# A change to a kernel

A Trainium2 kernel in raw Bass for eight cores. Each change is traced through the code before it is run; then its result is given, and at the end why.

## The inputs

From the reference program:

~~~python
D_MODEL = 4096
BATCH = 1
SEQ = 256
DEPTH = 2
CHUNK = 64
N_META = 16
EPS = 1e-6
NEG_INF = -1e30
A_HEADS = 32
A_KV_HEADS = 4
HEAD_DIM = 64
A_WIDTH = A_HEADS * HEAD_DIM
KV_WIDTH = A_KV_HEADS * HEAD_DIM
WINDOW = 128
WINDOW_CHUNKS = WINDOW // CHUNK
POOL_WINDOWS = (2, 4, 8, 16)
B_GROUPS = len(POOL_WINDOWS)
B_WIDTH = D_MODEL - A_WIDTH
B_GROUP_WIDTH = B_WIDTH // B_GROUPS
C_WIDTH = D_MODEL
CONV_WIDTH = 31
REL_BUCKETS = 32
REL_MAX_DIST = 128
N_EVEN = (DEPTH + 1) // 2
N_ODD = DEPTH // 2
AB_IN = A_WIDTH + 2 * KV_WIDTH + A_WIDTH + B_WIDTH + B_WIDTH
AB_SPLITS = (A_WIDTH, A_WIDTH + KV_WIDTH, A_WIDTH + 2 * KV_WIDTH,
             2 * A_WIDTH + 2 * KV_WIDTH, 2 * A_WIDTH + 2 * KV_WIDTH + B_WIDTH)
C_IN = 3 * C_WIDTH
kernel_name = "hybrid_swa_pool_conformer_trunk"
_drawn_inputs = setup_inputs
def setup_inputs(seed: int = 0) -> dict:
    key = jax.random.key(seed)
    ks = jax.random.split(key, 20)
    f32 = jnp.float32
    nrm = lambda k, shape, s: jax.random.normal(k, shape, f32) * s
    return {
        "x": nrm(ks[0], (BATCH, SEQ, D_MODEL), 1.0),
        "meta_tokens": nrm(ks[1], (N_META, D_MODEL), 1.0),
        "norm_g": 1.0 + nrm(ks[2], (DEPTH, D_MODEL), 0.02),
        "final_norm_g": 1.0 + nrm(ks[3], (D_MODEL,), 0.02),
        "rel_bias": nrm(ks[4], (REL_BUCKETS, A_HEADS), 0.5),
        "w_in_ab": nrm(ks[5], (N_EVEN, D_MODEL, AB_IN), D_MODEL ** -0.5),
        "attn_sinks": nrm(ks[6], (N_EVEN, A_HEADS), 0.5),
        "w_pool": nrm(ks[7], (N_EVEN, B_GROUPS, B_GROUP_WIDTH, B_GROUP_WIDTH), B_GROUP_WIDTH ** -0.5),
        "pool_scale": 1.0 + nrm(ks[8], (N_EVEN, B_WIDTH), 0.05),
        "w_out_ab": nrm(ks[9], (N_EVEN, A_WIDTH + B_WIDTH, D_MODEL), (A_WIDTH + B_WIDTH) ** -0.5),
        "w_in_c": nrm(ks[10], (N_ODD, D_MODEL, C_IN), D_MODEL ** -0.5),
        "dw_w": nrm(ks[11], (N_ODD, CONV_WIDTH, C_WIDTH), CONV_WIDTH ** -0.5),
        "dw_b": nrm(ks[12], (N_ODD, C_WIDTH), 0.02),
        "ln_g": 1.0 + nrm(ks[13], (N_ODD, C_WIDTH), 0.02),
        "ln_b": nrm(ks[14], (N_ODD, C_WIDTH), 0.02),
        "w_out_c": nrm(ks[15], (N_ODD, C_WIDTH, D_MODEL), C_WIDTH ** -0.5),
    }
def setup_inputs(seed=0):
    import zlib
    import numpy as np
    out = dict(_drawn_inputs(seed))
    spreads = {}
    factors = {'norm_g': 3.877,
     'final_norm_g': 8.048,
     'attn_sinks': 64.0,
     'pool_scale': 3.112,
     'dw_b': 4.754,
     'ln_g': 38.569,
     'ln_b': 37.122}
    for name, (base, spread) in spreads.items():
        noise = np.random.default_rng([zlib.crc32(name.encode()), seed]).standard_normal(out[name].shape)
        drawn = base * np.exp(spread * noise) if base else spread * noise
        out[name] = __import__('jax').numpy.asarray(drawn.astype(out[name].dtype))
    for name, factor in factors.items():
        out[name] = (out[name] * factor).astype(out[name].dtype)
    return out
~~~

## The kernel

This version passes the check below. Parts that the changes do not touch are left out, as marked.

~~~python
from contextlib import ExitStack
import math
import numpy as np
import concourse.bass as bass
from concourse import mybir
F32 = mybir.dt.float32
ALU = mybir.AluOpType
ACT = mybir.ActivationFunctionType
AX = mybir.AxisListType
P = 128
D = 4096
KB = D // P
META, SEQ, CHUNK = 16, 256, 64
HEADS, KV, HD = 32, 4, 64
SCALE = HD ** -0.5
TAPS = 31
POOL_W = (2, 4, 8, 16)
EPS = 1e-6
NEG = -1e30
CORES = 8
WORKERS = CORES // 2
NEW = SEQ // WORKERS
HOLD = 53
TG = 32
GROUPS = 3
OWN = GROUPS * TG
LEAD = 16
BAND = 3 * CHUNK
KEYS = BAND + META
OWN_AT = BAND - OWN
HN0 = OWN_AT - LEAD
HN = LEAD + OWN
SUMS = KEYS + GROUPS + 2
ROUNDS = 2 * GROUPS
HEADS_R = 4
PAIRS = 5
MORE = 5
ROW = 2
CH = 2048
STRIP = 512
STRIPS = CH // STRIP
UNITS = {"q": (1, 32), "kv": (1, 8), "ga": (1, 32), "gb": (1, 32), "u": (1, 32), "pool": (1, 4), "out0": (2, 32),
         "vg": (4, 32), "gc": (2, 32), "out1": (2, 32)}
STAGES = (("q", 0), ("ga", 0), ("gb", 0), ("u", 0), ("out0", 0), ("out0", 1), ("gc", 0),
          ("vg", 0), ("vg", 1), ("vg", 2), ("vg", 3), ("gc", 1), ("out1", 0), ("out1", 1))
NCH = {name: n for name, (_, n) in UNITS.items()}
CHUNKS = sum(k * n for k, n in UNITS.values())
POOL_AFTER = ("out0", 0, 7)
X_PARTS = ((0, 1), (1, 3)) + tuple((4 * g, 4) for g in range(1, 8))
X_BEFORE = {0: (0,), 1: (1,), 2: (2,), **{5 * g - 3 - (5 * g - 3) % 2: (g + 1,) for g in range(2, 8)}}
KV_AFTER = {("q", 0, 4 * j + 3): j for j in range(UNITS["kv"][1])}
COLS = {}
NCOL = 0
for _n, _k in (("g0", KB), ("mask", GROUPS * KEYS), ("inv", len(POOL_W) * OWN), ("sink", 2 * HEADS_R), ("g1", KB),
               ("lng", KB), ("lnb", KB), ("dwb", KB), ("pscale", KB // 2), ("dww", KB * TAPS)):
    COLS[_n] = NCOL
    NCOL += _k
EARLY = COLS["mask"]
MATS = ("ident", "same")
def streamed():
    order = []
    for name, k in STAGES:
        for j in range(NCH[name]):
            order.append((name, k, j))
            if (name, k, j) in KV_AFTER:
                order.append(("kv", 0, KV_AFTER[name, k, j]))
            if (name, k, j) == POOL_AFTER:
                order.extend(("pool", 0, i) for i in range(NCH["pool"]))
    return order
PLACE = {chunk: c for c, chunk in enumerate(streamed())}
def place(name, k, j):
    return PLACE[name, k, j]
def end(name, k):
    return place(name, k, NCH[name] - 1) + 1
POOL_FROM = place("gb", 0, 20)
ATTENDED = place("gb", 0, 22)
def loads():
    room = [[(0, CHUNKS)] for _ in range(PAIRS)] + [
        [(end("kv", 0), CHUNKS)],
        [(end("ga", 0), CHUNKS)],
        [(ATTENDED, CHUNKS)],
        [(end("kv", 0), end("pool", 0))],
        [(end("kv", 0), POOL_FROM), (end("pool", 0), end("gc", 0))]]
    free = [0] * len(room)
    out, slot, after = [], {}, {}
    c = 0
    while c < CHUNKS:
        open_ = {p: min(max(free[p], a) for a, b in spans if c + ROW <= b)
                 for p, spans in enumerate(room) if any(c + ROW <= b for _, b in spans)}
        pair = min(open_, key=lambda p: (open_[p], p))
        pairs = (pair,)
        n = ROW * len(pairs)
        after[c] = max(open_[p] for p in pairs)
        slot.update({c + i: ROW * pairs[0] + i for i in range(n)})
        out.extend([(c, 1), (c + 1, 1)] if c in (0, CHUNKS - 2) else [(c, n)])
        c += n
        for p in pairs:
            free[p] = c
    return out, slot, after
TRANSFERS, SLOT, USED_BEFORE = loads()
LANDED = {}
_count = [0] * ROW * (PAIRS + MORE)
for _c, _n in TRANSFERS:
    _count[SLOT[_c]] += 16
    LANDED.update({_c + _i: (SLOT[_c], _count[SLOT[_c]]) for _i in range(_n)})
def build(nc, works_in, wstream, xt, cols_in, bias_in, rows_in, mats_in, gf_in, out):
    with ExitStack() as ctx:
        def sb(name, shape):
            return ctx.enter_context(nc.sbuf_tensor(name, shape, F32))
        def sem(name):
            return ctx.enter_context(nc.semaphore(name))
        raw = sb("raw", [P, ROW * PAIRS, CH])
        cols = sb("cols", [P, NCOL])
        mats = sb("mats", [P, len(MATS), P])
        ones = sb("ones", [P, P])
        own_store = sb("own", [P, KB * HN])
# ... lines 117 to 129 left out
        def carver(store, size):
            at = 0
            def carve(n, start=None):
                nonlocal at
                at = (at if start is None else start) + n
                assert at <= size
                return store[:, at - n:at]
            return carve
        work = carver(sb("work", [P, 4 * KB * OWN]), 4 * KB * OWN)
        xT = work(KB * KEYS, 0).rearrange("p (k t) -> p k t", k=KB)
        sq = work(2 * 4 * KEYS).rearrange("p (s k t) -> p s k t", s=2, k=4)
        sq_sum = work(len(X_PARTS) * KEYS).rearrange("p (g t) -> p g t", g=len(X_PARTS))
        sq_all = work(2 * P)
        hp = work(2 * 4 * 4 * OWN, 4 * 2 * STRIP).rearrange("p (i f k t) -> p i f k t", i=2, f=4, k=4)
# ... lines 144 to 149 left out
        ycT = work(KB * NEW).rearrange("p (k t) -> p k t", k=KB)
        more_w = work(ROW * CH, 4 * 2 * STRIP + 2 * CH)
        more_h = work(ROW * CH, 0)
        more_p = work(ROW * CH)
        attn = carver(sb("attn", [P, 13952]), 13952)
        half = HEADS_R * KEYS
# ... lines 156 to 172 left out
        def bias_of(r, n):
            rows, first = (bias_first, 0) if r < 4 else (bias_last, 4)
            return rows[:, HEADS_R * (r - first):HEADS_R * (r - first + n), :]
        yT = attn(KB * OWN, 0).rearrange("p (k t) -> p k t", k=KB)
        yb = attn(GROUPS * STRIP).rearrange("p (g c) -> p g c", g=GROUPS)
        more_a = attn(2 * ROW * CH)
        junk = attn(STRIP)
        part = attn(4 * NEW).rearrange("p (i t) -> p i t", i=4)
# ... lines 181 to 186 left out
        sqc = [half.rearrange("p (k t) -> p k t", k=KB // 2)
               for half in (prod_store[:, 0:KB // 2 * NEW], attn(KB // 2 * NEW, 0))]
        rooms = [(0, raw[:, :, :].rearrange("p n w -> p (n w)")), (ROW * PAIRS, more_w), (ROW * (PAIRS + 1), more_a),
                 (ROW * (PAIRS + 3), more_h), (ROW * (PAIRS + 4), more_p)]
        def block_of(c, at, n):
            first, room = [r for r in rooms if r[0] <= SLOT[c]][-1]
            i = CH * (SLOT[c] - first) + at
            return room[:, i:i + n]
        ps = ctx.enter_context(nc.psum_tensor("ps", [P, 8, STRIP], F32))
        def col(name, i=0, n=1):
            return cols[:, COLS[name] + i:COLS[name] + i + n]
        def mat(name):
            return mats[:, MATS.index(name), :]
        def blocks(name, k0, n, t):
            return col(name, k0, n).unsqueeze(2).broadcast_to([P, n, t])
        raw_full = [sem(f"raw_full{s}") for s in range(ROW * (PAIRS + MORE))]
        chunks_used = sem("chunks_used")
        x_loaded = [sem(f"x_loaded{g}") for g in range(len(X_PARTS))]
        gain_in = sem("gain_loaded")
        cols_in_s = sem("columns_loaded")
        mats_in_s = sem("matrices_loaded")
# ... lines 208 to 220 left out
        hn_ready = sem("own_normalised")
        pooled = sem("pooled")
        q_copied = sem("q_copied")
        q_turned = sem("q_turned")
        qT_ready = sem("qT_ready")
        kT_ready = sem("kT_ready")
        vT_copied = sem("values_copied")
        v_turned = sem("values_turned")
        v_ready = sem("v_ready")
        s_done = sem("scores_done")
        s_out = sem("scores_out")
        nm_ready = sem("neg_max_ready")
        sd_ready = sem("sink_diff_ready")
        exp_done = sem("exp_done")
        p_turned = sem("probs_turned")
        pt_ready = sem("probs_t_ready")
        pv_done = sem("pv_done")
        ya_out = sem("attention_out")
        gate_a = sem("gate_a_ready")
        gate_b = sem("gate_b_ready")
        ya_ready = sem("ya_ready")
        yaT_ready = sem("yaT_ready")
        d_copied = sem("pooled_u_copied")
        d_turned = sem("pooled_u_turned")
        dT_ready = sem("pooled_u_t_ready")
        yb_ready = sem("yb_ready")
        ybT_ready = sem("ybT_ready")
        h_ready = sem("h_ready")
        h_squared = sem("h_squared")
        h1T_ready = sem("h1T_ready")
        rms1_mm = sem("rms1_summed")
        rms1_out = sem("rms1_added")
        rstd1_ready = sem("rstd1_ready")
        sig_done = sem("glu_sigmoid_ready")
        u_ready = sem("glu_ready")
        uT_ready = sem("glu_t_ready")
        conv_done = sem("conv_done")
        ln_mean_mm = sem("ln_mean_summed")
        parts_added = sem("ln_parts_added")
        centred = sem("ln_centred")
        squares_added = sem("ln_squares_added")
        ln_squared = sem("ln_squared")
        ln_var_mm = sem("ln_var_summed")
        ln_scaled = sem("ln_scaled")
        ln_silu = sem("ln_silu_ready")
        gate_c = sem("gate_c_ready")
        cT_ready = sem("gate_c_t_ready")
        yc_ready = sem("yc_ready")
        h2_squared = sem("h2_squared")
        h2_gained = sem("final_gain_applied")
        rms2_mm = sem("rms2_summed")
        rstd2_ready = sem("rstd2_ready")
        out_ready = [sem(f"out_ready{n}") for n in range(2)]
        out_done = sem("out_stored")
        dve_step = sem("dve_step")
        held = sem("held")
        block = ctx.enter_context(nc.Block())
        @block.sync
        def _(sp):
            with sp.If(sp.value_load(works_in, min_val=0, max_val=1) == 1):
                for c, n in TRANSFERS:
                    for part_ in X_BEFORE.get(c, ()):
                        k0, kn = X_PARTS[part_]
                        sp.dma_start(xT[:, k0:k0 + kn, :], xt[:, k0:k0 + kn, :]).then_inc(x_loaded[part_], 16)
                    if USED_BEFORE.get(c):
                        if SLOT[c] // ROW in (PAIRS, PAIRS + 3, PAIRS + 4):
                            sp.wait_ge(hn_ready, 4)
                        if SLOT[c] // ROW == PAIRS + 1:
                            sp.wait_ge(s_out, 4)
                        if SLOT[c] // ROW == PAIRS + 2:
                            sp.wait_ge(yaT_ready, GROUPS)
                        sp.wait_ge(chunks_used, USED_BEFORE[c])
                    sp.dma_start(block_of(c, 0, n * CH), wstream[:, c:c + n, :].rearrange("p n w -> p (n w)"))\
                        .then_inc(raw_full[SLOT[c]], 16)
                for g in range(2):
                    sp.wait_ge(out_ready[0], g + 1)
                    sp.dma_start(out[:, 0, g, :], o[:, 0, g, :]).then_inc(out_done, 16)
                sp.wait_ge(out_done, 64)
        @block.gpsimd
        def _(pool):
            with pool.If(pool.value_load(works_in, min_val=0, max_val=1) == 1):
                nc.gpsimd.memset(ones[:, :], 1.0).then_inc(ones_set, 1)
                nc.gpsimd.memset(sq_all[:, KEYS:], 1.0).then_inc(ones_set, 1)
                pool.wait_ge(bias_in_s, 32)
                pool.wait_ge(cols_in_s, 16)
                for g in range(GROUPS):
                    rows = bias_of(2 * g, 2)
                    nc.gpsimd.tensor_tensor(rows, rows,
                                            col("mask", KEYS * g, KEYS).unsqueeze(1).broadcast_to([P, 8, KEYS]),
                                            ALU.add).then_inc(bias_ready, 1)
        @block.tensor
        def _(pe):
            with pe.If(pe.value_load(works_in, min_val=0, max_val=1) == 1):
                def landed(c):
                    slot, count = LANDED[c]
                    pe.wait_ge(raw_full[slot], count)
                def unit(name, k, bank, stationary, groups, free=(), late=(), hooks=(), ready=(), onto=None):
                    hooks, ready = dict(hooks), dict(ready)
                    for j in range(NCH[name]):
                        for task in hooks.get(j, ()):
                            task()
                        if j == 0:
                            for s, n in free:
                                pe.wait_ge(s, n)
                            if onto is not None:
                                for i, g in enumerate(groups):
                                    nc.tensor.matmul(ps[:, bank + i, :], mat("ident"), onto(g), start=True, stop=False)
                        if j in ready:
                            pe.wait_ge(*ready[j])
                        c = place(name, k, j)
                        landed(c)
                        for i, g in enumerate(groups):
                            if j == 0 and i in late:
                                pe.wait_ge(*late[i])
                            for s in range(STRIPS):
                                mm = nc.tensor.matmul(ps[TG * s:TG * s + TG, bank + i, :], stationary(j, s, g),
                                                      block_of(c, STRIP * s, STRIP),
                                                      start=j == 0 and onto is None, stop=j == NCH[name] - 1)
                        mm.then_inc(chunks_used, 1)
                def own_x(kb, s, g):
                    return xT[:, kb, OWN_AT + TG * g:OWN_AT + TG * g + TG]
                def own(kb, s, g):
                    return hown[:, kb, LEAD + TG * g:LEAD + TG * g + TG]
                def input_sums():
                    pe.wait_ge(ones_set, 2)
                    pe.wait_ge(sq_total, 1)
                    nc.tensor.matmul(ps[:, 3, 0:KEYS], ones[:, :], sq_all[:, 0:KEYS], start=True, stop=True)
                    for g in range(GROUPS):
                        for s in range(STRIPS):
                            at = OWN_AT + TG * g
                            nc.tensor.matmul(ps[TG * s:TG * s + TG, 3, KEYS + g:KEYS + g + 1], sq_all[:, at:at + TG],
                                             ones[:, 0:1], start=True, stop=True)
                    for i in range(2):
# ... lines 354 to 357 left out
                def keys_values(j):
                    def task():
                        c = place("kv", 0, j)
                        landed(c)
                        for kb in range(4 * j, 4 * j + 4):
                            for b, bank in enumerate((6, 7, 4, 5)):
                                mm = nc.tensor.matmul(ps[:, bank, 0:KEYS], block_of(c, STRIP * (kb % 4) + P * b, P),
                                                      xT[:, kb, :], start=kb == 0, stop=kb == KB - 1)
                        mm.then_inc(chunks_used, 1)
                    return task
                def values_turn():
                    pe.wait_ge(vT_copied, 2)
                    pe.wait_ge(qT_ready, 2)
                    for b in range(2):
                        nc.tensor.transpose(ps[:, 7, P * b:P * b + P], vT[:, b, 0:P], mat("ident"))
                        tr = nc.tensor.transpose(ps[0:KEYS - P, 7, KV * HD + P * b:KV * HD + P * b + P],
                                                 vT[:, b, P:KEYS], mat("ident"))
                    tr.then_inc(v_turned, 1)
                def turn(bank, src, done, *waits):
                    def task():
                        for s, n in waits:
                            pe.wait_ge(s, n)
                        for b in range(4):
                            tr = nc.tensor.transpose(ps[:, bank, P * b:P * b + P], src[:, P * b:P * b + P],
                                                     mat("ident"))
                        tr.then_inc(done, 1)
                    return task
# ... lines 385 to 400 left out
                def probs_turn(r):
                    def task():
                        pe.wait_ge(exp_done, r + 1)
                        for e in range(HEADS_R):
                            nc.tensor.transpose(ps[:, 6, P * e:P * e + P], lg[:, e, 0:P], mat("ident"))
                            tr = nc.tensor.transpose(ps[0:KEYS - P, 7, P * e:P * e + P], lg[:, e, P:KEYS],
                                                     mat("ident"))
                        tr.then_inc(p_turned, 1)
                    return task
                def weighted_values(r):
                    def task():
                        pe.wait_ge(pt_ready, r + 1)
                        for e in range(HEADS_R):
                            par, b = e // 2, e % 2
                            for s in range(STRIPS):
                                out_ = ps[TG * s:TG * s + TG, 6, HD * (2 * b + par):HD * (2 * b + par) + HD]
                                lhs = slice(P * e + TG * s, P * e + TG * s + TG)
                                kv = slice(HD * s, HD * s + HD)
                                nc.tensor.matmul(out_, pt[:, 0, lhs], v[:, 0, kv], start=True, stop=False)
                                mm = nc.tensor.matmul(out_, pt[0:KEYS - P, 1, lhs], v[0:KEYS - P, 1, kv],
                                                      start=False, stop=True)
                        mm.then_inc(pv_done, 1)
                    return task
                def pool_products():
                    pe.wait_ge(dT_ready, GROUPS)
                    for j in range(NCH["pool"]):
                        c = place("pool", 0, j)
                        landed(c)
                        for g in range(GROUPS):
                            for s in range(STRIPS):
                                mm = nc.tensor.matmul(ps[TG * s:TG * s + TG, 3 + g, :], dT[:, g, j, TG * s:TG * s + TG],
                                                      block_of(c, STRIP * s, STRIP),
                                                      start=j == 0, stop=j == NCH["pool"] - 1)
                        mm.then_inc(chunks_used, 1)
                def hidden_sums():
                    pe.wait_ge(h_squared, 2 * GROUPS)
                    for n in range(2):
                        mm = nc.tensor.matmul(ps[:, 6, 0:GROUPS], mat("same"), ssq[:, n, :], start=n == 0, stop=n == 1)
                    mm.then_inc(rms1_mm, 1)
                def token_sums(parts, bank, done, *waits):
                    def task():
                        for s, n in waits:
                            pe.wait_ge(s, n)
                        for i, src in enumerate(parts):
                            mm = nc.tensor.matmul(ps[:, bank, 0:NEW], ones[:, :], src, start=i == 0,
                                                  stop=i == len(parts) - 1)
                        mm.then_inc(done, 1)
                    return task
                every = tuple(range(GROUPS))
                unit("q", 0, 0, own_x, every, ready={k0: (xg_ready, g + 1) for g, (k0, _) in enumerate(X_PARTS)},
                     hooks={**{4 * g + 4: [keys_values(g)] for g in range(7)}, 30: [input_sums]})
                keys_values(7)()
                pe.wait_ge(mats_in_s, 16)
                unit("ga", 0, 3, own, every, free=((var_ready, 1),), late={1: (vT_copied, 1), 2: (vT_copied, 2)},
                     ready={8 * i: (hn_ready, i + 1) for i in range(4)}, hooks={
                    2: [turn(6, q[:, 0, :], q_turned, (q_copied, 1), (kT_ready, 1))],
                    3: [turn(7, q[:, 1, :], q_turned, (q_copied, 2))],
                    5: [values_turn],
                    6: [turn(6, q[:, 2, :], q_turned, (q_copied, 3), (qT_ready, 1))],
                    9: [scores(0)], 12: [probs_turn(0)], 14: [weighted_values(0)],
                    16: [scores(1)], 19: [probs_turn(1)], 21: [weighted_values(1)],
                    23: [scores(2)], 26: [probs_turn(2)], 28: [weighted_values(2)], 30: [scores(3)]})
                unit("gb", 0, 0, own, every, free=((q_copied, 3),), hooks={
                    2: [probs_turn(3)], 4: [weighted_values(3)],
                    6: [scores(4)], 9: [probs_turn(4)], 11: [weighted_values(4)],
                    13: [scores(5)], 16: [probs_turn(5)], 18: [weighted_values(5)]})
                unit("u", 0, 3, lambda kb, s, g: hp[:, kb // 4 % 2, s, kb % 4, TG * g:TG * g + TG], every,
                     free=((gate_a, 3),), ready={4 * i: (pooled, i + 1) for i in range(8)})
                unit("out0", 0, 0, lambda kb, s, g: yT[:, kb, TG * g:TG * g + TG], every, free=((gate_b, 3),),
                     ready={0: (yaT_ready, 3), 16: (ybT_ready, 3)}, hooks={
                    2: [turn(6, d[:, 0, :], d_turned, (d_copied, 1))],
                    3: [turn(7, d[:, 1, :], d_turned, (d_copied, 2))],
                    5: [turn(6, d[:, 2, :], d_turned, (d_copied, 3), (dT_ready, 1))],
                    8: [pool_products]})
                unit("out0", 1, 3, lambda kb, s, g: yT[:, kb, TG * g:TG * g + TG], every, free=((yb_ready, 3),))
                def h1(kb, s, g):
                    return h1T[:, kb, TG * g:TG * g + TG]
                unit("gc", 0, 0, h1, every[1:], free=((h_ready, 3),), ready={0: (h1T_ready, 3), 16: (h1T_ready, 6)},
                     hooks={16: [hidden_sums]})
                unit("vg", 0, 3, h1, every, free=((h_ready, 6),))
                unit("vg", 1, 0, h1, every, free=((gate_c, 2),))
                unit("vg", 2, 3, h1, every, free=((u_ready, 3),))
                unit("vg", 3, 0, h1, every, free=((u_ready, 6),))
                unit("gc", 1, 3, h1, every[1:], free=((u_ready, 9),), hooks={
                    22: [token_sums([part[:, i, :] for i in range(4)], 7, ln_mean_mm, (parts_added, 4))],
                    25: [token_sums([part[:, i, :] for i in range(2)], 6, ln_var_mm, (squares_added, 2),
                                    (rms1_out, 1))]})
                def yc(kb, s, g):
                    return ycT[:, kb, TG * (g - 1):TG * g]
                unit("out1", 0, 0, yc, every[1:], free=((u_ready, 12),), onto=lambda g: h[:, g, 0, :],
                     ready={0: (yc_ready, 1), 16: (yc_ready, 2)})
                def first_sums():
                    pe.wait_ge(h2_squared, 2)
                    pe.wait_ge(centred, 1)
                    nc.tensor.matmul(ps[:, 7, 0:2], mat("same"), ss2[:, 0, :], start=True, stop=False)
                unit("out1", 1, 3, yc, every[1:], free=((gate_c, 4),), onto=lambda g: h[:, g, 1, :],
                     hooks={6: [first_sums]})
                pe.wait_ge(h2_squared, 4)
                nc.tensor.matmul(ps[:, 7, 0:2], mat("same"), ss2[:, 1, :], start=False, stop=True).then_inc(rms2_mm, 1)
        @block.vector
        def _(dve):
            works = dve.value_load(works_in, min_val=0, max_val=1)
            with dve.If(works == 0):
                idle = raw[0:1, :, :]
                nc.vector.memset(idle, 0.0).then_inc(held, 1)
                for i in range(HOLD):
                    dve.wait_ge(held, i + 1)
                    nc.vector.tensor_tensor(idle, idle, idle, ALU.mult).then_inc(held, 1)
                dve.wait_ge(held, HOLD + 1)
            with dve.If(works == 1):
                steps = 0
                def after(ins):
                    nonlocal steps
                    steps += 1
                    ins.then_inc(dve_step, 1)
                    return steps
                def variance(src, r):
                    nc.vector.tensor_scalar(r[:, 0, :], src, 1.0 / D, EPS, ALU.mult, ALU.add).then_inc(var_ready, 1)
                def inverse_root(k, r):
                    var, t, root = r[:, 0, :], r[:, 1, :], r[:, 2, :]
                    dve.wait_ge(root_ready, k)
                    n = after(nc.vector.reciprocal(root, root))
                    dve.wait_ge(dve_step, n)
                    n = after(nc.vector.tensor_tensor(t, root, root, ALU.mult))
                    dve.wait_ge(dve_step, n)
                    n = after(nc.vector.scalar_tensor_tensor(t, t, -0.5, var, ALU.mult, ALU.mult))
                    dve.wait_ge(dve_step, n)
                    return nc.vector.scalar_tensor_tensor(root, t, 1.5, root, ALU.add, ALU.mult)
                def pool_tokens(i):
                    k0 = 4 * i
                    if i == 0:
                        dve.wait_ge(chunks_used, POOL_FROM)
                    if i >= 2:
                        dve.wait_ge(pooled, i)
                        dve.wait_ge(chunks_used, place("u", 0, k0 - 5) + 1)
                    src = hown[:, k0:k0 + 4, :]
                    a, w = src, 1
                    for f in range(4):
                        while w < POOL_W[f]:
                            b = pb if a is pa else pa
                            n = after(nc.vector.tensor_tensor(b[:, :, 2 * w - 1:], a[:, :, 2 * w - 1:],
                                                              a[:, :, w - 1:HN - w], ALU.add))
                            dve.wait_ge(dve_step, n)
                            a, w = b, 2 * w
                        inv = col("inv", OWN * f, OWN).unsqueeze(1).broadcast_to([P, 4, OWN])
                        dst = hp[:, i % 2, f, :, :]
                        n = after(nc.vector.tensor_tensor(dst, a[:, :, LEAD:], inv, ALU.mult))
                        dve.wait_ge(dve_step, n)
                        ins = nc.vector.tensor_tensor(dst, dst, src[:, :, LEAD:], ALU.subtract)
                    ins.then_inc(pooled, 1)
                def softmax_max(r):
                    def two(x):
                        return x.rearrange("p (a b) -> p a b", a=2)
                    sink = col("sink", HEADS_R * (r % 2), HEADS_R)
                    dve.wait_ge(s_done, r + 1)
                    nc.vector.scalar_tensor_tensor(
                        lg.rearrange("p (a b) k -> p a (b k)", a=2), ps[:, 6:8, 0:2 * KEYS], SCALE,
                        bias_of(r, 1).rearrange("p (a b) k -> p a (b k)", a=2),
                        ALU.mult, ALU.add).then_inc(s_out, 1)
                    dve.wait_ge(s_out, r + 1)
                    i = after(nc.vector.tensor_reduce(mx, lg, AX.X, ALU.max))
                    dve.wait_ge(dve_step, i)
                    i = after(nc.vector.tensor_tensor(mx, mx, sink, ALU.max))
                    dve.wait_ge(dve_step, i)
                    nc.vector.tensor_scalar(nm, mx, -1.0, None, ALU.mult).then_inc(nm_ready, 1)
                    dve.wait_ge(nm_ready, r + 1)
                    nc.vector.tensor_tensor(sd, nm, sink, ALU.add).then_inc(sd_ready, 1)
                def softmax_sum(r):
                    dve.wait_ge(exp_done, r + 1)
                    i = after(nc.vector.tensor_tensor(tot, sm, es, ALU.add))
                    dve.wait_ge(dve_step, i)
                    return after(nc.vector.reciprocal(rec, tot))
                def attention_out(r, i):
                    dve.wait_ge(pv_done, r + 1)
                    dve.wait_ge(dve_step, i)
                    at = 256 * (r % 2)
                    nc.vector.tensor_tensor(
                        ya[:, r // 2, at:at + 256].rearrange("p (b a c) -> p b a c", b=2, a=2),
                        ps[:, 6, 0:256].rearrange("p (b a c) -> p b a c", b=2, a=2),
                        rec.rearrange("p (a b) -> p b a", a=2).unsqueeze(3).broadcast_to([P, 2, 2, HD]),
                        ALU.mult).then_inc(ya_out, 1)
                def group(x, k0, g, n=16):
                    return x[:, k0:k0 + n, TG * g:TG * g + TG]
                def turned(dst, src):
                    return nc.vector.transpose(dst, src.rearrange("p (b c) -> p b c", c=TG))
                dve.wait_ge(gain_in, 16)
                for g, (k0, n) in enumerate(X_PARTS):
                    dve.wait_ge(sq_ready, g + 1)
                    k = slice(k0, k0 + n)
                    nc.vector.tensor_tensor(xT[:, k, :], xT[:, k, :], blocks("g0", k0, n, KEYS), ALU.mult)\
                        .then_inc(xg_ready, 1)
                    nc.vector.tensor_reduce(sq_sum[:, g, :], sq[:, g % 2, 0:n, :].rearrange("p k t -> p t k"), AX.X,
                                            ALU.add).then_inc(sq_added, 1)
                dve.wait_ge(sq_added, len(X_PARTS))
                nc.vector.tensor_reduce(sq_all[:, 0:KEYS], sq_sum.rearrange("p g t -> p t g"), AX.X, ALU.add)\
                    .then_inc(sq_total, 1)
# ... lines 597 to 600 left out
                nc.vector.tensor_copy(rcol[:, :], root0[:, 2, KEYS:SUMS]).then_inc(rstd0_ready, 1)
                dve.wait_ge(xg_ready, len(X_PARTS))
                for i in range(4):
                    nc.vector.tensor_tensor(hown[:, 8 * i:8 * i + 8, :], xT[:, 8 * i:8 * i + 8, HN0:HN0 + HN],
                                            root0[:, 2, HN0:HN0 + HN].unsqueeze(1).broadcast_to([P, 8, HN]),
                                            ALU.mult).then_inc(hn_ready, 1)
# ... lines 607 to 641 left out
                def hidden(n):
                    dve.wait_ge(chunks_used, end("out0", n))
                    for g in range(GROUPS):
                        nc.vector.tensor_tensor(h[:, g, n, :], ps[:, 3 * n + g, :], h[:, g, n, :], ALU.add)\
                            .then_inc(h_ready, 1)
                def hidden_t(n):
                    i = 0
                    for g in range(GROUPS):
                        dve.wait_ge(h_ready, GROUPS * n + g + 1)
                        i = after(turned(group(h1T, 16 * n, g), h[:, g, n, :]))
                    for g in range(GROUPS):
                        dve.wait_ge(dve_step, i - GROUPS + 1 + g)
                        nc.vector.tensor_tensor(group(h1T, 16 * n, g), group(h1T, 16 * n, g),
                                                blocks("g1", 16 * n, 16, TG), ALU.mult).then_inc(h1T_ready, 1)
# ... lines 656 to 665 left out
                def glu(i):
                    bank = 3 - 3 * (i % 2)
                    for g in range(GROUPS):
                        dve.wait_ge(sig_done, GROUPS * i + g + 1)
                        nc.vector.scalar_tensor_tensor(sg[:, g, :], ps[:, bank + g, 0:STRIP // 2], root1[:, 2, g:g + 1],
                                                       sg[:, g, :], ALU.mult, ALU.mult).then_inc(u_ready, 1)
                    if i:
                        dve.wait_ge(conv_done, i)
                    for g in range(GROUPS):
                        dve.wait_ge(u_ready, GROUPS * i + g + 1)
                        turned(group(uT, 0, g, 8), sg[:, g, :]).then_inc(uT_ready, 1)
                def by_token(x):
                    return x.rearrange("p k t -> p t k")
                def convolve(i):
                    dve.wait_ge(uT_ready, GROUPS * (i + 1))
                    for f in range(8):
                        k0 = 8 * i + f
                        first = uT[:, f, OWN - NEW - TAPS + 1:OWN]
                        windows = bass.AP(first.tensor, first.offset, [first.ap[0], (1, NEW), (1, TAPS)])
                        taps = col("dww", TAPS * k0, TAPS).unsqueeze(1)
                        step = after(nc.vector.tensor_tensor(prod, windows, taps.broadcast_to([P, NEW, TAPS]),
                                                             ALU.mult))
                        dve.wait_ge(dve_step, step)
                        step = after(nc.vector.tensor_reduce(y[:, k0, :], prod, AX.X, ALU.add))
                        dve.wait_ge(dve_step, step)
                    yn = y[:, 8 * i:8 * i + 8, :]
                    nc.vector.tensor_tensor(yn, yn, blocks("dwb", 8 * i, 8, NEW), ALU.add).then_inc(conv_done, 1)
                    dve.wait_ge(conv_done, i + 1)
                    nc.vector.tensor_reduce(part[:, i, :], by_token(yn), AX.X, ALU.add).then_inc(parts_added, 1)
                def gate_t(n):
                    for g in range(2):
                        dve.wait_ge(gate_c, 2 * n + g + 1)
                        turned(group(ycT, 16 * n, g), sgc[:, g, :]).then_inc(cT_ready, 1)
                gate_t(0)
                for i in range(4):
                    glu(i)
                    convolve(i)
                def tokens(row):
                    return row.unsqueeze(1).broadcast_to([P, KB, NEW])
                dve.wait_ge(ln_mean_mm, 1)
                i = after(nc.vector.tensor_scalar(mu[:, :], ps[:, 7, 0:NEW], 1.0 / D, None, ALU.mult))
                dve.wait_ge(dve_step, i)
                nc.vector.tensor_tensor(y, y, tokens(mu[:, :]), ALU.subtract).then_inc(centred, 1)
                for n in range(2):
                    dve.wait_ge(ln_squared, n + 1)
                    nc.vector.tensor_reduce(part[:, n, :], by_token(sqc[n]), AX.X, ALU.add)\
                        .then_inc(squares_added, 1)
                dve.wait_ge(ln_var_mm, 1)
                variance(ps[:, 6, 0:NEW], root2)
                i = after(inverse_root(3, root2))
                dve.wait_ge(dve_step, i)
                i = after(nc.vector.tensor_tensor(y, y, tokens(root2[:, 2, :]), ALU.mult))
                dve.wait_ge(dve_step, i)
                i = after(nc.vector.tensor_tensor(y, y, blocks("lng", 0, KB, NEW), ALU.mult))
                dve.wait_ge(dve_step, i)
                nc.vector.tensor_tensor(y, y, blocks("lnb", 0, KB, NEW), ALU.add).then_inc(ln_scaled, 1)
                dve.wait_ge(ln_silu, 1)
                for n in range(2):
                    if n:
                        gate_t(1)
                    dve.wait_ge(cT_ready, 2 * n + 2)
                    k = slice(16 * n, 16 * n + 16)
                    nc.vector.tensor_tensor(ycT[:, k, :], ycT[:, k, :], y[:, k, :], ALU.mult).then_inc(yc_ready, 1)
                dve.wait_ge(gf_in_s, 16)
                for n in range(2):
                    for g in range(2):
                        dve.wait_ge(h2_squared, 2 * n + g + 1)
                        nc.vector.tensor_tensor(o[:, n, g, :], ps[:, 3 * n + g, :], gf[:, n, :], ALU.mult)\
                            .then_inc(h2_gained, 1)
                dve.wait_ge(rms2_mm, 1)
                variance(ps[:, 7, 0:2], root3)
                inverse_root(4, root3).then_inc(rstd2_ready, 1)
                dve.wait_ge(rstd2_ready, 1)
                for g in range(2):
                    nc.vector.tensor_scalar(o[:, 0, g, :], o[:, 0, g, :], root3[:, 2, g:g + 1], None, ALU.mult)\
                        .then_inc(out_ready[0], 1)
        @block.scalar
        def _(act):
            with act.If(act.value_load(works_in, min_val=0, max_val=1) == 1):
                def copy(dst, src, done):
                    nc.scalar.activation(dst, src, ACT.Copy).then_inc(done, 1)
                def root(k, r):
                    act.wait_ge(var_ready, k)
                    nc.scalar.activation(r[:, 2, :], r[:, 0, :], ACT.Sqrt).then_inc(root_ready, 1)
                act.dma_start(cols[:, 0:EARLY], cols_in[:, 0:EARLY]).then_inc(gain_in, 16)
                for g, (k0, n) in enumerate(X_PARTS):
                    act.wait_ge(x_loaded[g], 16)
                    if g >= 2:
                        act.wait_ge(sq_added, g - 1)
                    nc.scalar.activation(sq[:, g % 2, 0:n, :], xT[:, k0:k0 + n, :], ACT.Square).then_inc(sq_ready, 1)
                    if g == 6:
                        act.dma_start(mats[:, :, :], mats_in).then_inc(mats_in_s, 16)
                        act.dma_start(cols[:, EARLY:], cols_in[:, EARLY:]).then_inc(cols_in_s, 16)
                        act.dma_start(bias_first, bias_in[:, 0:4 * HEADS_R, :]).then_inc(bias_in_s, 16)
                        act.dma_start(bias_last, bias_in[:, 4 * HEADS_R:, :]).then_inc(bias_in_s, 16)
                root(1, root0)
                act.wait_ge(chunks_used, end("kv", 0))
                for b in range(2):
                    copy(vT[:, b, :], ps[:, 4 + b, 0:KEYS], vT_copied)
                act.wait_ge(rstd0_ready, 1)
                for g in range(GROUPS):
                    nc.scalar.activation(q[:, g, :], ps[:, g, :], ACT.Copy, scale=rcol[:, g:g + 1]).then_inc(q_copied, 1)
                def queries_t(g, bank):
                    act.wait_ge(q_turned, g + 1)
                    copy(qT[g].rearrange("p b c -> p (b c)"), ps[:, bank, :], qT_ready)
                queries_t(0, 6)
                queries_t(1, 7)
                act.wait_ge(v_turned, 1)
                nc.scalar.activation(v[0:KEYS - P, 1, :], ps[0:KEYS - P, 7, KV * HD:], ACT.Copy,
                                     scale=rcol[0:KEYS - P, 4:5])
                nc.scalar.activation(v[:, 0, :], ps[:, 7, 0:KV * HD], ACT.Copy, scale=rcol[:, 3:4]).then_inc(v_ready, 1)
                queries_t(2, 6)
                def exps(r):
                    act.wait_ge(nm_ready, r + 1)
                    for e in range(HEADS_R):
                        nc.scalar.activation(lg[:, e, :], lg[:, e, :], ACT.Exp, bias=nm[:, e:e + 1],
                                             accum_out=sm[:, e:e + 1])
                    act.wait_ge(sd_ready, r + 1)
                    nc.scalar.activation(es, sd, ACT.Exp).then_inc(exp_done, 1)
                def probs_t(r):
                    act.wait_ge(p_turned, r + 1)
                    nc.scalar.activation(pt[0:KEYS - P, 1, :], ps[0:KEYS - P, 7, :], ACT.Copy)
                    copy(pt[:, 0, :], ps[:, 6, :], pt_ready)
                for r in range(3):
                    exps(r)
                    probs_t(r)
                act.wait_ge(chunks_used, end("ga", 0))
                for g in range(GROUPS):
                    nc.scalar.activation(sga[:, g, :], ps[:, 3 + g, :], ACT.Silu).then_inc(gate_a, 1)
                for r in range(3, ROUNDS):
                    exps(r)
                    probs_t(r)
                act.wait_ge(chunks_used, end("gb", 0))
                for g in range(GROUPS):
                    nc.scalar.activation(yb[:, g, :], ps[:, g, :], ACT.Silu).then_inc(gate_b, 1)
                act.wait_ge(chunks_used, end("u", 0))
                for g in range(GROUPS):
                    copy(d[:, g, :], ps[:, 3 + g, :], d_copied)
                for g, bank in enumerate((6, 7, 6)):
                    act.wait_ge(d_turned, g + 1)
                    copy(dT[:, g, :, :].rearrange("p b c -> p (b c)"), ps[:, bank, :], dT_ready)
                act.wait_ge(chunks_used, end("pool", 0))
                act.dma_start(h.rearrange("p g n c -> p (g n c)"), rows_in).then_inc(h_in, 16)
                act.dma_start(gf.rearrange("p n c -> p (n c)"), gf_in).then_inc(gf_in_s, 16)
# ... lines 810 to 818 left out
                def rstd1(g):
                    return root1[:, 2, g:g + 1]
                def gate(i):
                    act.wait_ge(chunks_used, end("vg", i))
                    if i:
                        act.wait_ge(uT_ready, GROUPS * i)
                    bank = 3 - 3 * (i % 2)
                    for g in range(GROUPS):
                        nc.scalar.activation(sg[:, g, :], ps[:, bank + g, STRIP // 2:], ACT.Sigmoid, scale=rstd1(g))\
                            .then_inc(sig_done, 1)
                def gate_silu(n):
                    act.wait_ge(chunks_used, end("gc", n))
                    if n:
                        act.wait_ge(cT_ready, 2 * n)
                    for g in range(2):
                        nc.scalar.activation(sgc[:, g, :], ps[:, 3 * n + g, :], ACT.Silu, scale=rstd1(g + 1))\
                            .then_inc(gate_c, 1)
# ... lines 836 to 865 left out
def buckets(rel):
    n = np.abs(rel)
    nf = np.maximum(n, 1).astype(np.float32)
    large = 8 + (np.log(nf / np.float32(8)) / np.float32(math.log(16.0)) * np.float32(8)).astype(np.int32)
    return np.where(rel > 0, 16, 0) + np.where(n < 8, n, np.minimum(large, 15))
def worker_tables(w):
    p0 = META + NEW * w - (OWN - NEW)
    keys = np.concatenate([np.arange(p0 + OWN - BAND, p0 + OWN), np.arange(META)])
    queries = np.arange(p0, p0 + OWN)
    chunk_q, chunk_k = (queries - META) // CHUNK, (keys - META) // CHUNK
    band = (keys[None] >= META) & (queries[:, None] >= META) & (chunk_k[None] <= chunk_q[:, None]) \
        & (chunk_k[None] >= chunk_q[:, None] - 1)
    seen = np.where(np.arange(KEYS)[None] >= BAND, True, band)
    mask = np.where(seen, 0.0, NEG).astype(np.float32)
    inv = np.array([1.0 / np.clip(queries + 1, 1, w_) for w_ in POOL_W], np.float32)
    return keys, queries, mask, buckets(keys[None] - queries[:, None]), inv
def kernel(**inputs):
# ... lines 883 to 886 left out
    def units(w):
        return w.reshape(KB, P, -1, CH).transpose(2, 0, 1, 3).reshape(-1, P, CH)
    turn = np.arange(D).reshape(2, STRIPS, KB // 2, TG).swapaxes(1, 2).reshape(D)
    glu = w_c[:, 0:2 * D].reshape(D, 2, 2, STRIPS, 2, STRIP // 2).transpose(0, 2, 4, 3, 1, 5).reshape(D, 2 * D)
    kv = w_ab[:, 2048:2560].reshape(8, 4, P, STRIP).transpose(0, 2, 1, 3).reshape(8, P, CH)
    pool = a["w_pool"][0].reshape(4, 4, P, STRIP).transpose(1, 2, 0, 3).reshape(4, P, CH)
    parts = {"q": units(w_ab[:, 0:2048]), "kv": kv, "ga": units(w_ab[:, 2560:4608]), "u": units(w_ab[:, 4608:6656]),
             "gb": units(w_ab[:, 6656:8704]), "pool": pool, "out0": units(a["w_out_ab"][0][turn]), "vg": units(glu[turn]),
             "gc": units(w_c[turn, 2 * D:]), "out1": units(a["w_out_c"][0][turn])}
    wstream = np.stack([parts[name][NCH[name] * k + j] for name, k, j in streamed()], 1)
    def chan(v):
        return v.reshape(-1, P).T
    def strips(v):
        return np.tile(v.reshape(GROUPS, TG, *v.shape[1:]).swapaxes(0, 1), (STRIPS,) + (1,) * v.ndim)
# ... lines 901 to 909 left out
    for core in range(CORES):
        keys, queries, mask, bucket, inv = worker_tables(core // 2)
        xt = tokens[far + keys].T.reshape(KB, P, KEYS).transpose(1, 0, 2)
        rows = tokens[far + queries].reshape(GROUPS, TG, 2, STRIPS, STRIP).transpose(3, 1, 0, 2, 4).reshape(P, -1)
        bias = a["rel_bias"][bucket][:, :, heads].reshape(GROUPS, TG, KEYS, 4, 8).transpose(3, 1, 0, 4, 2)
        cols = np.concatenate([chan(a["norm_g"][0]), strips(mask).reshape(P, -1),
                               np.broadcast_to(inv.reshape(1, -1), (P, inv.size)), sink, chan(a["norm_g"][1][turn]),
                               chan(a["ln_g"][0][turn]), chan(a["ln_b"][0][turn]), chan(a["dw_b"][0][turn]), chan(a["pool_scale"][0][turn[:D // 2]]),
                               dww], 1)
        one = {"w_stream": wstream, "x_t": xt, "cols_in": cols, "bias_in": bias.reshape(P, 2 * GROUPS * HEADS_R, KEYS),
               "rows_in": rows, "mats_in": mats, "gf_in": gf}
        in_maps.append({k: np.ascontiguousarray(v) for k, v in one.items()})
    nc = bacc.Bacc("TRN2", target_bir_lowering=False, num_devices=1)
    aps = {k: nc.dram_tensor(k, v.shape, F32, kind="ExternalInput").ap() for k, v in in_maps[0].items()}
    for core in range(CORES):
        in_maps[core]["works"] = np.array([[core % 2 == 0]], np.int32)
    out = nc.dram_tensor("out_t", (P, 2, 2, STRIP), F32, kind="ExternalOutput").ap()
    works = nc.dram_tensor("works", (1, 1), mybir.dt.int32, kind="ExternalInput").ap()
    build(nc, works, aps["w_stream"], aps["x_t"], aps["cols_in"], aps["bias_in"], aps["rows_in"], aps["mats_in"],
          aps["gf_in"], out)
    r = run_bass_kernel_spmd(nc, in_maps, core_ids=list(range(CORES)))
# ... lines 931 to 934 left out
~~~

## The check

Each version is built for the chip and then run in the instruction-level simulator with its race detector on. The run must end, and the outputs must be finite and agree with the reference within bounds. A version can fail by a data race, a semaphore race, a deadlock, NaN or inf, wrong values, a read of memory that it has not written, or a refusal by the build. The simulator fills memory that was never written with NaN and refuses most reads of bytes that still belong to an earlier tile.

## Change 1, to the kernel above

~~~diff
--- before.py
+++ after.py
@@ -20,7 +20,7 @@
 CORES = 8
 WORKERS = CORES // 2
 NEW = SEQ // WORKERS
-HOLD = 53
+HOLD = 66
 TG = 32
 GROUPS = 3
 OWN = GROUPS * TG
@@ -47,7 +47,7 @@
 CHUNKS = sum(k * n for k, n in UNITS.values())
 POOL_AFTER = ("out0", 0, 7)
 X_PARTS = ((0, 1), (1, 3)) + tuple((4 * g, 4) for g in range(1, 8))
-X_BEFORE = {0: (0,), 1: (1,), 2: (2,), **{5 * g - 3 - (5 * g - 3) % 2: (g + 1,) for g in range(2, 8)}}
+X_BEFORE = {1: (1,), 2: (2,), **{5 * g - 3 - (5 * g - 3) % 2: (g + 1,) for g in range(2, 8)}}
 KV_AFTER = {("q", 0, 4 * j + 3): j for j in range(UNITS["kv"][1])}
 COLS = {}
 NCOL = 0
@@ -277,11 +277,18 @@
         block = ctx.enter_context(nc.Block())
         @block.sync
         def _(sp):
+            def x_load(i):
+                k0, n = X_PARTS[i]
+                sp.dma_start(xT[:, k0:k0 + n, :], xt[:, k0:k0 + n, :]).then_inc(x_loaded[i], 16)
+            def load(c, n):
+                sp.dma_start(block_of(c, 0, n * CH), wstream[:, c:c + n, :].rearrange("p n w -> p (n w)"))\
+                    .then_inc(raw_full[SLOT[c]], 16)
+            x_load(0)
+            load(*TRANSFERS[0])
             with sp.If(sp.value_load(works_in, min_val=0, max_val=1) == 1):
-                for c, n in TRANSFERS:
-                    for part_ in X_BEFORE.get(c, ()):
-                        k0, kn = X_PARTS[part_]
-                        sp.dma_start(xT[:, k0:k0 + kn, :], xt[:, k0:k0 + kn, :]).then_inc(x_loaded[part_], 16)
+                for c, n in TRANSFERS[1:]:
+                    for i in X_BEFORE.get(c, ()):
+                        x_load(i)
                     if USED_BEFORE.get(c):
                         if SLOT[c] // ROW in (PAIRS, PAIRS + 3, PAIRS + 4):
                             sp.wait_ge(hn_ready, 4)
@@ -290,8 +297,7 @@
                         if SLOT[c] // ROW == PAIRS + 2:
                             sp.wait_ge(yaT_ready, GROUPS)
                         sp.wait_ge(chunks_used, USED_BEFORE[c])
-                    sp.dma_start(block_of(c, 0, n * CH), wstream[:, c:c + n, :].rearrange("p n w -> p (n w)"))\
-                        .then_inc(raw_full[SLOT[c]], 16)
+                    load(c, n)
                 for g in range(2):
                     sp.wait_ge(out_ready[0], g + 1)
                     sp.dma_start(out[:, 0, g, :], o[:, 0, g, :]).then_inc(out_done, 16)
@@ -501,12 +507,15 @@
         def _(dve):
             works = dve.value_load(works_in, min_val=0, max_val=1)
             with dve.If(works == 0):
-                idle = raw[0:1, :, :]
+                idle = raw[0:1, ROW:, :]
                 nc.vector.memset(idle, 0.0).then_inc(held, 1)
                 for i in range(HOLD):
                     dve.wait_ge(held, i + 1)
                     nc.vector.tensor_tensor(idle, idle, idle, ALU.mult).then_inc(held, 1)
                 dve.wait_ge(held, HOLD + 1)
+                dve.wait_ge(raw_full[0], 16)
+                dve.wait_ge(x_loaded[0], 16)
+                dve.wait_ge(gain_in, 16)
             with dve.If(works == 1):
                 steps = 0
                 def after(ins):
@@ -741,13 +750,13 @@
                         .then_inc(out_ready[0], 1)
         @block.scalar
         def _(act):
+            act.dma_start(cols[:, 0:EARLY], cols_in[:, 0:EARLY]).then_inc(gain_in, 16)
             with act.If(act.value_load(works_in, min_val=0, max_val=1) == 1):
                 def copy(dst, src, done):
                     nc.scalar.activation(dst, src, ACT.Copy).then_inc(done, 1)
                 def root(k, r):
                     act.wait_ge(var_ready, k)
                     nc.scalar.activation(r[:, 2, :], r[:, 0, :], ACT.Sqrt).then_inc(root_ready, 1)
-                act.dma_start(cols[:, 0:EARLY], cols_in[:, 0:EARLY]).then_inc(gain_in, 16)
                 for g, (k0, n) in enumerate(X_PARTS):
                     act.wait_ge(x_loaded[g], 16)
                     if g >= 2:
~~~

### Trace

1. The diff, in order.
 - `HOLD = 53` becomes 66: the number of idle-core `tensor_tensor` trips and the value that semaphore `held` reaches.
 - `X_BEFORE` loses key 0; keys 1, 2 and the comprehension stay.
 - `sync`: new helpers `x_load` and `load`. `x_load(0)` and `load(*TRANSFERS[0])` move ahead of the `If`; the loop runs over `TRANSFERS[1:]`. This touches `xT`, `raw`, `x_loaded[0]`, `raw_full[0]`.
 - The old inline weight DMA becomes `load(c, n)`.
 - `vector`, idle branch: `idle` becomes `raw[0:1, ROW:, :]`, and three waits follow the hold: `raw_full[0]`, `x_loaded[0]`, `gain_in`.
 - `scalar`: the `cols[:, 0:EARLY]` DMA moves ahead of the `If`.

2. Which slot does the first weight transfer take? In `loads()` at c = 0, `free` is all 0, and pairs 0 to 4 have span (0, CHUNKS), so they open at 0. The other rooms open at `end("kv", 0)` or later. `min` with key `(open_[p], p)` gives pair 0, so `SLOT[0]` = 0 and `SLOT[1]` = 1. Because c is in `(0, CHUNKS - 2)`, the output is `(0, 1), (1, 1)`. So `TRANSFERS[0]` is (0, 1), and `load(0, 1)` writes `block_of(0, 0, 2048)`. The room is `(0, raw...)`, i = 0, giving raw slot 0, elements 0 to 2047 on all partitions. It increments `raw_full[0]` by 16.

3. Worker core, sync order. Before: X part 0, chunk 0, part 1, chunk 1, part 2, chunks 2 and 3, and so on. After: `x_load(0)`, `load(0, 1)`, then the register load, then c = 1 with `X_BEFORE[1]` = (1,), c = 2 with (2,). For g = 2, 5·2−3 = 7, minus 1, gives key 6 with part 3; g = 3 gives key 12 with part 4; g = 7 gives 32 with part 8. All the keys in the comprehension are even, matching the even starts of two-chunk transfers. Parts 0 to 8 are each loaded once, and `X_PARTS` has 2 + 7 = 9 entries. Is chunk 0 loaded twice? No: `TRANSFERS[1:]` drops exactly one entry, and `USED_BEFORE[0]` is 0, so no wait was lost with it. The per-slot counts in `LANDED` are computed over all of `TRANSFERS`, and slot 0 still receives 16 first, then 32 at its reuse.

4. Does anything on the worker write the early destinations before they are filled? The gpsimd `memset` calls write `ones` and `sq_all[:, KEYS:]`. `sq_all` is carved from `work` after `xT`, `sq` and `sq_sum`, with no restart offset, so it lies beyond `xT`. `raw` slot 0 is written on a worker only by sync DMAs, since the idle branch is not taken. `cols` is written by two ACT DMAs over disjoint columns, split at `EARLY`. Those pairs are disjoint.

5. Worker readers. ACT reads `xT` after `act.wait_ge(x_loaded[g], 16)`. DVE reads the `g0` columns after `dve.wait_ge(gain_in, 16)`. PE reads slot 0 after `landed(0)`, which is `raw_full[0]` at 16. The next DMA into slot 0 follows `sp.wait_ge(chunks_used, USED_BEFORE[c])`. Each guard survives the move, and each DMA still carries its own completion increment of 16.

6. Idle core, memory. Three DMAs now run with nothing ordering them against the DVE loop: xT block 0, raw slot 0, and `cols[:, 0:EARLY]`. The old `idle` covered slots 0 to 9 of partition 0 and would have met the slot 0 DMA. The new `raw[0:1, ROW:, :]` has ROW = 2 and covers slots 2 to 9, elements 4096 to 20479 of the row. Slot 0 ends at 2047, and slot 1 is not loaded on an idle core because `TRANSFERS[1]` is inside the `If`. A gap of one slot separates the two. The `xT` and `cols` tensors are separate allocations from `raw`. No overlap follows.

7. Idle core, DVE loop. The memset gives `held` = 1. Trip i = 0 waits for 1 and raises it to 2; trip 33 waits for 34 and raises it to 35; trip 65 waits for 66 and raises it to 67. The last wait is HOLD + 1 = 67. Every in-place multiply waits for its predecessor, so the same-engine read-after-write hazard the Trainium skill describes in "VectorE: DVE Perf Modes" is covered. Both inputs start at partition 0, hence in one quadrant. The shape is [1, 8, 2048], the old form with fewer rows, and the memset fills it, so no unwritten byte is read; the values stay 0. Work is 66·16384 = 1,081,344 elements against 53·20480 = 1,085,440, so the duration hardly moves.

8. Idle core, new waits. Can `raw_full[0]` reach 16? Its one DMA is ahead of the `If` on sync, so it is issued on every core. `x_loaded[0]` likewise. `gain_in` gets 16 from the ACT DMA, also ahead of its `If`. Each has exactly one increment on that core, so no other DMA can fill the count. The skill's "DMA: Bandwidth & Descriptors" says only the full 16 means all data landed, and the waits ask for 16. The kernel therefore does not end with a transfer in flight.

9. Does an idle core need inputs it lacks? The `for core in range(CORES)` loop builds an `in_maps` entry with `w_stream`, `x_t` and `cols_in` for all eight, with `core // 2` giving valid worker tables, so the sources exist and are finite. `works` selects the branches only.

10. Names and legality. `x_load` and `load` bind `k0`, `n` and `c` locally; `i` in the sync loop is passed as an argument. `sp.dma_start` and `act.dma_start` before `value_load` are plain HWDGE copies of the same shapes as before. Neither DMA consumes the register that `value_load` yields. The register condition still guards everything after it. A further question is whether the early ACT DMA can be overtaken by the later one to `cols[:, EARLY:]`: it can complete in any order, but the two use different semaphores, `gain_in` and `cols_in_s`.

11. Weighing. No count, slot or wait disagrees. The riskiest new access is the unconditional DMA into `raw` slot 0 beside the idle DVE loop; `idle = raw[0:1, ROW:, :]` keeps them apart, and `dve.wait_ge(raw_full[0], 16)` closes its completion. The forecast is a pass.

Verdict before the run: it passes the check (chance of passing: 94 in 100).

### Result

The version passed the check. It also gave the right result on a Trainium2 chip.

## Why change 1 passed

A near version failed with a semaphore race:

~~~text
SemaphoreRace: The program ends on core 0 but no engine of the core is ordered after these semaphore increments. Wait for each on core 0 before the program ends (a plain Pool drain also waits for Pool's own DMAs):
  semaphore $100 raw_full0: SP (I-53) (incremented it to 16)
  semaphore $121 x_loaded0: SP (I-52) (incremented it to 16)
  semaphore $130 gain_loaded: Activation (I-7464) (incremented it to 16)
~~~

From that version to this one:

~~~diff
--- before.py
+++ after.py
@@ -514,4 +514,7 @@
                     nc.vector.tensor_tensor(idle, idle, idle, ALU.mult).then_inc(held, 1)
                 dve.wait_ge(held, HOLD + 1)
+                dve.wait_ge(raw_full[0], 16)
+                dve.wait_ge(x_loaded[0], 16)
+                dve.wait_ge(gain_in, 16)
             with dve.If(works == 1):
                 steps = 0
~~~

The easiest place to break is the idle arm. `x_load(0)`, `load(*TRANSFERS[0])` and the DMA into `cols[:, 0:EARLY]` now run ahead of each `If`, so an idle core starts three transfers whose readers all sit in worker arms.

The near version lacks only the waits on `raw_full[0]`, `x_loaded[0]` and `gain_in`. Its message names those three semaphores, each incremented to 16, and states the deciding rule: some engine of the core must be ordered after each increment before the program ends. This version's three `dve.wait_ge(..., 16)` lines in the `works == 0` arm meet it. The full 16 also means the data has landed, as the Trainium skill says in "DMA: Bandwidth & Descriptors".

The message says core 0, although `core % 2 == 0` makes core 0 a worker, whose arm does wait for all three. It does not name the arm; the idle arm is the likely one, since the added lines there remove the error.

The second risk is the DMA into raw slot 0, elements 0 to 2047. `idle = raw[0:1, ROW:, :]` starts at element 4096, so the idle loop never touches it. The old `raw[0:1, :, :]` beside this early DMA is not run.

The trace in hindsight. The forecast was right. Step 8 decided it by tying each early DMA to one idle-arm wait for 16; step 6 closed the overlap with raw slot 0. Step 1 is false where it says 66 is "the value that semaphore `held` reaches": the memset and 66 multiplies bring it to 67, as step 7 counts. These numbers recount: keys 6, 12 and 32, slot 0, elements 4096 to 20479, and 1,081,344 against 1,085,440. Step 8 treated the waits as protection against ending with a transfer in flight and did not state that the checker rejects a DMA's unobserved increment; the near version's message supplies that rule. The passing run and the right result on the chip settle the doubts of steps 6, 8 and 10 for this version. Step 4's claim that nothing else on a worker writes raw slot 0 or the early columns also covers left-out lines, which cannot be read here; the passing run supports it.

To carry over. When a DMA moves ahead of a per-core `If`, check that the arm which does not use its data still waits for its full semaphore count before the program ends, and that this arm's own writes avoid the DMA's destination.
